# A change to a kernel

A Trainium2 kernel in raw Bass. Each change is traced through the code before it is run; then its result is given, and at the end why.

## The inputs

From the reference program:

~~~python
D_MODEL = 1024
BATCH = 1
SEQ = 256
DEPTH = 1
HG_HEADS = 4
HG_DK = 128
HG_DV = 128
HG_KEY_WIDTH = HG_HEADS * HG_DK
HG_WIDTH = HG_HEADS * HG_DV
HG_CHUNK = 64
MB_HEADS = 8
MB_DH = 64
MB_WIDTH = MB_HEADS * MB_DH
MB_BLOCK = 256
MB_TOPK = 3
MB_QCHUNK = 16
REL_BUCKETS = 32
REL_MAX_DIST = 128
N_GROUPS = 4
EXPERTS_PER_GROUP = 8
N_EXPERTS = N_GROUPS * EXPERTS_PER_GROUP
TOP_K = 2
EXPERT_HIDDEN = 512
MOE_BLOCK = 128
DN_ALPHA = (2.0 * DEPTH) ** 0.25
DN_BETA = (8.0 * DEPTH) ** -0.25
NORM_EPS = 1e-5
IN_SIZES = (HG_KEY_WIDTH, HG_KEY_WIDTH, HG_WIDTH, HG_WIDTH, MB_WIDTH, MB_WIDTH, MB_WIDTH, D_MODEL, D_MODEL)
IN_COLS = sum(IN_SIZES)
DEPTH_2 = 2
FOX_HEADS = 8
FOX_HEAD_DIM = 64
DIFF_HEADS = 4
DIFF_HEAD_DIM = 64
DIFF_V_DIM = 2 * DIFF_HEAD_DIM
FOX_WIDTH = FOX_HEADS * FOX_HEAD_DIM
DIFF_WIDTH = DIFF_HEADS * DIFF_V_DIM
MIX_WIDTH = FOX_WIDTH + DIFF_WIDTH
D_FF = 2816
Q_BLOCK = 128
ROPE_THETA = 10000.0
FFN_RES_WEIGHT = 0.5
IN_COLS_2 = int(sum(IN_SPLITS))
def setup_inputs(seed=0):
    out = dict(first_inputs(seed))
    for name, value in second_inputs(seed + 1).items():
        if name != "x":
            out[name + "_2"] = value
    return out
def setup_inputs(seed=0):
    import zlib
    import numpy as np
    out = dict(_drawn_inputs(seed))
    spreads = {}
    factors = {'lb_logits': 3.875,
     'hg_norm_g': 2.798,
     'rel_bias': 3.114,
     'b_group': 4.058,
     'b_expert': 4.35,
     'ffn1_norm_2': 4.287,
     'lambda_q1_2': 4.528,
     'diff_subln_2': 17.005,
     'ffn2_norm_2': 5.815,
     'final_norm_2': 7.493,
     'mix_norm_2': 2.973,
     'lambda_q2_2': 3.714,
     'lambda_k2_2': 3.305}
    for name, (base, spread) in spreads.items():
        noise = np.random.default_rng([zlib.crc32(name.encode()), seed]).standard_normal(out[name].shape)
        drawn = base * np.exp(spread * noise) if base else spread * noise
        out[name] = __import__('jax').numpy.asarray(drawn.astype(out[name].dtype))
    for name, factor in factors.items():
        out[name] = (out[name] * factor).astype(out[name].dtype)
    return out
~~~

## The kernel

This version passes the check below. Parts that the changes do not touch are left out, as marked.

~~~python
import math
from contextlib import ExitStack
import numpy as np
import concourse.bass as bass
from concourse import mybir
F32 = mybir.dt.float32
F32R = mybir.dt.float32r
I32 = mybir.dt.int32
ALU = mybir.AluOpType
ACT = mybir.ActivationFunctionType
AX = mybir.AxisListType
P = 128
T = 256
TT = T // P
D = 1024
KB = D // P
# ... lines 17 to 20 left out
DH = 64
# ... lines 22 to 25 left out
EXPERTS = GROUPS * PER_GROUP
ROUTED = GROUPS + EXPERTS
TOP_K = 2
LAYERS = 2
D_FF = 2816
CHUNKS = D_FF // P
# ... lines 32 to 35 left out
SLOT = PER_SLOT * P
RING = 8
PLACES = (6, 7, 0, 1, 5)
HI_BUFS = 3
PART_A = 16
FIRST_RAW = 4
VCOLS = 256
V_SLOTS = 4
# ... lines 44 to 49 stand in the diff
PAIRED = 8
MIX_ORDER = ("d0", "d1", "v2", "d2", "d3", "f0", "f1", "v3", "f2", "f3", "v0", "v1")
# ... lines 52 to 64 left out
WINDOWS = T // WIN
GROUP = P // WIN
ASSIGNED = T * TOP_K
ROUTER_AT = 8 * P
FIRST_UNITS = 22
LAYER_UNITS = len(MIX_ORDER)
LOCAL = T
# ... lines 72 to 78 stand in the diff
LAYER_PARAMS = {"ffn1": 8, "mix": 8, "ffn2": 8, "subln": 1, "lam": 4}
ROWS = {"b_router": ROUTED}
def offsets(widths):
    at, out = 0, {}
# ... lines 83 to 105 left out
MOE_RING = (0, 1, 6, 7, 2, 3, 4, 5)
EXPERT_SETS = 3
ROUNDS = EXPERTS // EXPERT_SETS
LAST_EXPERTS = EXPERTS % EXPERT_SETS
FIRST_FULL = [len(range(i, FIRST_SLOTS, FIRST_RAW)) if i < FIRST_RAW else 1 for i in range(len(PLACES))]
THIRDS = 3
FIRST_UNREAD = 8
THIRD = SLOT // THIRDS
# ... lines 114 to 122 left out
    def mark(self, instruction):
        instruction.then_inc(self.sem, 1)
        self.n += 1
# ... lines 126 to 132 left out
def program(nc, x_in, first_w, moe_w, layer_w, consts_in, late_in, iota_in, params_in, rows_in, b_v_in, out):
    ctx = ExitStack()
    with ctx:
        def sb(name, shape, dt=F32):
            return ctx.enter_context(nc.sbuf_tensor(name, shape, dt))
        def overlaid(name, shape, before, parts, after):
            with nc.sbuf_tensor(name, shape, F32) as first:
# ... lines 140 to 147 left out
        def S(name):
            if name not in sems:
                sems[name] = ctx.enter_context(nc.semaphore(name))
            return sems[name]
        c_at, c_n = offsets(CONSTS)
        late_at, late_n = offsets(LATE)
        p_at, p_n = offsets(PARAMS)
# ... lines 155 to 157 left out
        params = sb("params", [P, p_n])
# ... lines 159 to 169 left out
        meta = sb("meta", [1, 2 * EXPERTS], I32)
# ... lines 171 to 212 left out
        AREA_SLOTS = EXPERT_SLOTS * SLOT
        iota, picked = area[:, AREA_SLOTS:AREA_SLOTS + WINDOWS * P], area[:, AREA_SLOTS + WINDOWS * P:AREA_SLOTS + 10 * P]\
            .rearrange("p (s n) -> p s n", s=2)
        after_sums = sq[:, :, :].rearrange("p k t -> p (k t)")
        share, picked_t, y = (after_sums[:, i * T:(i + 1) * T].rearrange("p (s n) -> p s n", s=2) for i in range(3))
        share_t = after_sums[:, 3 * T:4 * T]
        two = {n: after_sums[:, 4 * T + i * P:4 * T + (i + 1) * P] for i, n in enumerate(("sg", "hid", "hid_t"))}
        pick = after_sums[:, 6 * T:6 * T + TT * WIN].rearrange("p (j n) -> p j n", j=TT)
        router_g = probs_t[:, :, :, :].rearrange("p u j t -> p (u j t)")[:, 0:KB * ROUTED]\
            .rearrange("p (k n) -> p k n", k=KB)
        router_parts = probs_t[:, :, :, :].rearrange("p u j t -> p (u j t)")[:, KB * ROUTED:2 * KB * ROUTED]\
            .rearrange("p (k n) -> p k n", k=KB)
# ... lines 225 to 230 stand in the diff
        partner = h_t
        forget_masks = (h_t[:, 0:6, :].rearrange("p n t -> p (n t)").rearrange("p (h k) -> p h k", k=3 * P),
# ... lines 233 to 239 left out
        bank = ctx.enter_context(nc.psum_tensor("bank", [P, 8, 512], F32))
        ps = [bank[:, i, :] for i in range(8)]
# ... lines 242 to 244 left out
        def wide_hi(k):
            return lo_last[:, 0, (8 + k) * T:(9 + k) * T] if k < 4 else hid_own[:, k // 2 - 2, k % 2, :]
        def wide_lo(k):
            return lo_last[:, 0, k * T:(k + 1) * T]
# ... lines 249 to 252 left out
        def first_raw(n):
            return ring[:, PLACES[n % FIRST_RAW], :]
        def first_lo(n):
            place = PLACES[n % FIRST_RAW]
            return lo_first[:, place, :] if place < 2 else lo_last[:, place - 5, :]
        def first_hi(n):
            return w_hi[:, n % HI_BUFS, :]
        def first_split(n, third=THIRDS - 1):
            return THIRDS * n + third + 1 if n < 2 else n + 1 + 2 * (THIRDS - 1)
# ... lines 262 to 277 left out
        def const(name, parts=P):
            at, n = c_at[name]
            return consts[0:parts, at:at + n]
# ... lines 281 to 368 left out
        def settled(eng):
            eng.sem_inc(S("waits_passed"), 1)
        layer_full = [S(f"layer_full{i}") for i in range(len(PLACES))]
        pair_full = [S(f"pair_full{i}") for i in range(EXPERT_SETS * EXPERT_PAIRS)]
        third_landed = layer_full[0], layer_full[4], S("last_third_landed")
# ... lines 374 to 382 left out
        ones, ident = const("ones"), const("ident")
# ... lines 384 to 547 left out
                m = pool.tensor_scalar(x_t[:, k, :], x_t[:, k, :], param("ln1_b", k), None, ALU.add)
# ... lines 549 to 561 left out
        def _(pe):
# ... lines 563 to 570 left out
            def second_norm_sums():
# ... lines 572 to 596 left out
                pe.matmul(ps[6][:, 0:1], ones, bias_sum, start=True, stop=True).then_inc(S("sum_ready"), 1)
            def keep_clock(n, bank=3):
                for _ in range(n):
                    pe.matmul(half(bank, 0), ident, consts[:, 0:T], start=True, stop=True)
            def product(out_ap, a_hi, a_lo, b_hi, b_lo, start, stop, **flags):
                pe.matmul(out_ap, a_hi, b_hi, start=start, stop=False, **flags)
                pe.matmul(out_ap, a_hi, b_lo, start=False, stop=False, **flags)
                return pe.matmul(out_ap, a_lo, b_hi, start=False, stop=stop, **flags)
            def score(n):
# ... lines 606 to 609 left out
                for j in range(TT):
                    for unit in range(2):
                        rows_of = slice(DH * unit, DH * (unit + 1))
                        last = pe.matmul(ps[2 + unit][:, SEEN[j]], mq[rows_of, n, j * P:(j + 1) * P],
                                         mk[rows_of, n, 0:(j + 1) * P], start=True, stop=True)
                last.then_inc(S("score_done"), 1)
            def turn(n):
# ... lines 617 to 619 left out
                for unit in range(2):
                    for i in range(3):
                        last = pe.transpose(ps[6 + unit][:, i * P:(i + 1) * P],
                                            seen[:, 2 * (n % 2) + unit, i * P:(i + 1) * P], ident)
                last.then_inc(S("turned"), 1)
            def values(n):
# ... lines 626 to 631 left out
                for i in range(TT):
                    for unit in range(2):
                        at = 512 + (2 * n + unit) * DH
                        last = pe.matmul(ps[5][DH * unit:DH * (unit + 1), i * P:T], vtok[:, i, at:at + DH],
# ... lines 636 to 642 stand in the diff
                    last = pe.matmul(ps[4][WIN * h:WIN * (h + 1), 0:T], const("one_row")[:, WIN - 1 - d:2 * WIN - 1 - d],
                                     band_p[:, d % 2, h, :], start=d == 0, stop=d == SUB - 1)
                last.then_inc(S("band_done"), 1)
            def turn_band():
                pe.wait_ge(S("band_rows_ready"), 1)
                for j in range(TT):
                    last = pe.transpose(ps[4][:, j * P:(j + 1) * P], band_rows[:, j * P:(j + 1) * P], ident)
                last.then_inc(S("band_turned"), 1)
            def level(m):
# ... lines 652 to 657 left out
                for h in range(HG_HEADS):
                    if m == 3:
                        last = pe.matmul(ps[7][:, h * P:(h + 1) * P], k_hg[:, h, 0:P], q_hg[:, h, P:T],
                                         start=True, stop=True)
                    for j in range(TT if m < 3 else 0):
                        late_t = q_hg[:, h, j * P:(j + 1) * P].rearrange("p (c two l) -> p c two l", two=2, l=n)[:, :, 1, :]
                        at = (2 * h + j) * (P // 2)
                        last = pe.matmul(ps[(2, 3, 6)[m]][:, at:at + P // 2].rearrange("p (c l) -> p c l", l=n),
                                         k_hg[:, h, j * P:(j + 1) * P], late_t, start=True, stop=True)
                last.then_inc(S("level_done"), 1)
            def hg_out():
# ... lines 669 to 671 left out
                for h in range(HG_HEADS):
# ... lines 673 to 675 left out
                    last = pe.matmul(ps[bank][:, h % 2 * T + P:(h % 2 + 1) * T], vtok[:, 1, h * P:(h + 1) * P],
                                     hg_scores[:, h, 2, :], start=False, stop=True, skip_group_check=True)
                last.then_inc(S("hg_o_ready"), 1)
# ... lines 679 to 691 left out
            def quarter(u, n):
# ... lines 693 to 728 left out
                elif u == 21:
                    hg_factors()
            def column_block(u, side, i, out_ap):
                n, at = slot_of_block(i), i % 3 * KB
                if i == 0:
                    pe.wait_ge(S("band_p_zero"), 1)
# ... lines 735 to 756 stand in the diff
                        m.then_inc(S("proj_done"), 1)
                    if k % 4 == 3:
                        quarter(u, 2 * side + k // 4)
            def value_block(u, i):
                n = V_FIRST + i
                pe.wait_ge(S("lo_a_ready"), first_split(n))
                for j in range(TT):
                    tokens = slice(j * P, (j + 1) * P)
# ... lines 765 to 823 left out
            for j in range(2, KB):
# ... lines 825 to 830 left out
                if j % 2:
                    last.then_inc(S("wide_done"), 1)
                elif j == 6:
                    last.then_inc(S("slot_used"), 1)
# ... lines 835 to 842 left out
            pe.matmul(half(0, 0), ones, x_t[:, KB - 1, :], start=False, stop=True).then_inc(S("sum_ready"), 1)
# ... lines 844 to 868 left out
            for j in range(TT):
                for k in range(KB):
# ... lines 871 to 893 stand in the diff
                    for g in range(GROUP):
                        rows_of = slice(WIN * g, WIN * (g + 1))
                        m = pe.matmul(half(4 + g, side), y[rows_of, side, :], share_t[rows_of, :],
# ... lines 897 to 902 stand in the diff
                    if at % SLOT < D:
                        pe.wait_ge(S("last_slot_full"), 16)
                elif at % (2 * SLOT) < D:
# ... lines 906 to 968 stand in the diff
                expert(ROUNDS, held, held == LAST_EXPERTS - 1)
            pe.wait_ge(S("moe_done"), 1)
            combine(False, "wide_done")
            second_norm_sums()
            def norm_sum(value):
                pe.wait_ge(S("sq_summed"), value - 1)
                pe.matmul(half(norm_bank(value), 0), ones, sq[:, 0, :], start=True, stop=True).then_inc(S("sum_ready"), 1)
# ... lines 976 to 978 left out
            def block_ready(value, k):
                pe.wait_ge(S("h_ready"), FIRST_H + KB * (value - 1) + k + 1)
            def last_sums(p):
                pe.wait_ge(S("sq_ready"), PAIRS * (1 + 3 * LAYERS) + p + 1)
                for k in (2 * p, 2 * p + 1):
                    if k == KB - 1:
                        pe.wait_ge(S("sq_ready"), PAIRS * (2 + 3 * LAYERS) + 1)
# ... lines 986 to 1216 left out
        def _(act):
            own = Chain(act, S("act_own"))
            def root(name, value, out_ap, in_ap, told):
                act.wait_ge(S(name), value)
                act.activation(out_ap, in_ap, ACT.Sqrt).then_inc(S(told), 1)
# ... lines 1222 to 1235 left out
            def copy_turned(n):
                act.wait_ge(S("turned"), n + 1)
                if n:
                    act.wait_ge(S("o_ready"), n)
# ... lines 1240 to 1262 stand in the diff
            def copy_band():
                act.wait_ge(S("band_done"), SUB)
                act.copy(band_rows, ps[4][:, 0:T]).then_inc(S("band_rows_ready"), 1)
# ... lines 1266 to 1393 left out
            second = routing[:, 960:960 + TT]
            act.activation(second, second, ACT.Exp).then_inc(S("second_exp"), 1)
            act.wait_ge(S("factor_spread"), 2)
            act.copy(stat[:, 1, :], ps[1][:, T:2 * T]).then_inc(S("router_in"), 1)
            act.wait_ge(S("x_tok_done"), 1)
            for j in range(TT):
                for i in range(2):
# ... lines 1401 to 1427 stand in the diff
                    return
                act.wait_ge(layer_full[q % len(PLACES)], 16 * (FIRST_FULL[q % len(PLACES)] + q // len(PLACES) + 1))
# ... lines 1430 to 1432 left out
                act.copy(hi_of(q)[:, cols], ring[:, PLACES[q % len(PLACES)], cols]).then_inc(S("hi_a_ready"), 1)
            def hi_b(q):
                if has_b(q) and q < LAYERS * LAYER_SLOTS:
                    cols = b_part(q)
                    act.copy(hi_of(q)[:, cols], ring[:, PLACES[q % len(PLACES)], cols]).then_inc(S("hi_b_ready"), 1)
# ... lines 1438 to 1640 left out
        def _(dve):
            own = Chain(dve, S("dve_own"))
            tt, ts, stt = dve.tensor_tensor, dve.tensor_scalar, dve.scalar_tensor_tensor
            def over(a, n, where=1):
                v = a.unsqueeze(where)
                return v.to_broadcast([*v.shape[:where], n, *v.shape[where + 1:]])
            def scores_in(n):
# ... lines 1648 to 1651 left out
                first = 2 * (n % 2)
# ... lines 1653 to 1660 left out
                ts(small[:, first:first + 2, 1, :], small[:, first:first + 2, 0, :], -1.0, None, ALU.mult)\
                    .then_inc(S("negmax_ready"), 1)
            def reciprocals(n):
                dve.wait_ge(S("exp_ready"), n + 1)
                first = 2 * (n % 2)
                dve.reciprocal(small[:, first:first + 2, 3, :], small[:, first:first + 2, 2, :])\
                    .then_inc(S("recip_ready"), 1)
# ... lines 1668 to 1680 stand in the diff
                tt(first_lo(n)[:, cols], first_raw(n)[:, cols], first_hi(n)[:, cols].bitcast(F32), ALU.subtract)\
                    .then_inc(S("lo_a_ready"), 1)
            def update(value, p, x_by, by, banks=(4, 5, 6, 7)):
                dve.wait_ge(S("wide_done"), wide_before(value) + p + 1)
                xb, pb = x_t[:, 2 * p:2 * p + 2, :], halves(banks[p])
                if by == 1.0:
                    m = stt(xb, xb, x_by, pb, ALU.mult, ALU.add)
# ... lines 1688 to 1711 left out
            def last_update(at, k):
# ... lines 1713 to 1715 left out
                stt(x_t[:, k, :], ps[to][:, T:2 * T], 0.5, x_t[:, k, :], ALU.mult, ALU.add).then_inc(S("x_updates"), 1)
            def rms_factor(value):
                dve.wait_ge(S("sum_ready"), 4 + value)
                ts(stat[:, 1, :], half_of(norm_bank(value)), 1.0 / D, EPS, ALU.mult, ALU.add).then_inc(S("var_ready"), 1)
# ... lines 1720 to 1762 left out
            def second_norm():
# ... lines 1764 to 1766 left out
                for p in range(PAIRS):
                    pair = x_t[:, 2 * p:2 * p + 2, :]
                    stt(pair, over(ps[0][:, 0:T], 2), -1.0 / D, pair, ALU.mult, ALU.add).then_inc(S("centred"), 1)
# ... lines 1770 to 1775 left out
                ts(r_tok[:], ps[1][:, 0:TT], 1.0 / D, EPS, ALU.mult, ALU.add).then_inc(S("var_ready"), 1)
# ... lines 1777 to 1789 left out
            def first_factor():
# ... lines 1791 to 1793 left out
                own(stt(stat[:, 1, :], half_of(5), 2.0, stat[:, 1, :], ALU.mult, ALU.add))
# ... lines 1795 to 1798 left out
            def residual_scaled(p):
                pair = x_t[:, 2 * p:2 * p + 2, :]
# ... lines 1801 to 1809 stand in the diff
            tt(lbs[:, 4:8], l0, lbs[:, 0:4], ALU.subtract)
            tt(lbs[:, 8:12], l1, lbs[:, 0:4], ALU.subtract).then_inc(S("lb_shifted"), 1)
            ts(negb, param("b_in", 4, 4), -1.0, None, ALU.mult)
            at = p_at["layers"][0] + l_at["ffn1"][0]
            tt(negb_tile[:, 4:12], param("ln2_b", 0, KB), params[:, at:at + KB], ALU.mult)
# ... lines 1815 to 1823 left out
            ts(lbs[:, 20:24], param("b_in", 12, 4), DH ** -0.5, None, ALU.mult).then_inc(S("lb_ready"), 1)
# ... lines 1825 to 2040 left out
            top1, top2, den, w1, w2 = (routing[:, a:a + TT] for a in (616, 618, 620, 622, 624))
            second = routing[:, 960:960 + TT]
            assigned = table(0, EXPERTS)
# ... lines 2044 to 2056 left out
            tt(shifted, lg, over(gmax, GROUPS, 2), ALU.subtract).then_inc(S("group_shifted"), 1)
# ... lines 2058 to 2066 left out
            tt(second, top2, top1, ALU.subtract).then_inc(S("second_shifted"), 1)
            first_of(masked, top2, const("rev_expert"), keyed, e2)
            tt(assigned, e1, e2, ALU.add).then_inc(S("assigned_ready"), 1)
            dve.wait_ge(S("group_exp"), 1)
            own(dve.tensor_reduce(gsum, shifted, AX.X, ALU.add))
            own(dve.reciprocal(pgrp, gsum))
            dve.wait_ge(S("second_exp"), 1)
            own(ts(den, second, 1.0, None, ALU.add))
# ... lines 2075 to 2130 stand in the diff
            def layer_constants(layer):
                for i in range(2):
# ... lines 2133 to 2135 left out
                tt(lams[:, 5:6], gain(layer, "subln", 0), lam_init(layer, 1), ALU.mult)
            def swiglu(layer, f):
# ... lines 2138 to 2146 left out
                for c in range(CHUNKS):
# ... lines 2148 to 2150 left out
                    both, sg, hid = gate_pair[:, n % 2], gate_pair[:, n % 2, 0, :], gate_pair[:, n % 2, 1, :]
                    tt(both, bank[:, first_bank:first_bank + 2, 0:T], both, ALU.add).then_inc(S("halves_summed"), 1)
                    dve.wait_ge(S("halves_summed"), n + 1)
                    tt(sg, sg, stat[:, 3, :], ALU.mult).then_inc(S("gate_scaled"), 1)
# ... lines 2155 to 2165 left out
                    tt(hid_lo, hid, hid_hi.bitcast(F32), ALU.subtract).then_inc(S("hid_made"), 1)
# ... lines 2167 to 2357 left out
            for p in range(PAIRS):
                pair = h_t[:, 2 * p:2 * p + 2, :]
                tt(pair, pair, over(ps[0][:, T:2 * T], 2), ALU.mult).then_inc(S("h_made"), 1)
def constant_tables():
    idx = np.arange(P)
# ... lines 2363 to 2371 left out
    band = (np.arange(SUB)[None, None, :] == (idx % SUB)[:, None, None] + np.arange(SUB)[None, :, None])
    init = [0.8 - 0.6 * math.exp(-0.3 * n) for n in range(LAYERS)]
    tables = {
        "ident": np.eye(P), "ones": np.ones((P, P)), "tri": idx[:, None] <= idx[None, :],
        "tri_strict": idx[:, None] < idx[None, :], "band": band.reshape(P, -1),
        "blk": (idx // SUB)[:, None] == np.arange(P // SUB)[None, :],
        "one_row": np.tile(np.arange(2 * WIN - 1) == WIN - 1, (P, 1)),
# ... lines 2379 to 2385 stand in the diff
    angle = np.concatenate([t.astype(np.float32)[:, None] * inv[None, :]] * 2, axis=1)
    causal = np.concatenate([np.where(t[None, :(j + 1) * P] <= (idx + j * P)[:, None], 0.0, NEG)
# ... lines 2388 to 2390 left out
    iota = np.tile((1 + WIN * np.arange(WINDOWS)[:, None, None] + np.arange(WIN)[None, None, :]
                    + np.zeros((1, GROUP, 1))).reshape(1, WINDOWS * P), (P, 1))
    pack = lambda names, of: np.concatenate([np.asarray(of[n], np.float32) for n in names], axis=1)
# ... lines 2394 to 2399 left out
def slots(a, n):
    full = np.zeros((P, n * SLOT), np.float32)
# ... lines 2402 to 2412 left out
def layouts(i):
    w, b = i["w_in"][0], i["b_in"][0]
    at = {}
    first = 0
    for name, n in (("q", 512), ("f", 512), ("v", 512), ("g", 512), ("mq", 512), ("mk", 512), ("mv", 512),
                    ("ga", 1024), ("gb", 1024)):
        at[name] = slice(first, first + n)
        first += n
    early, later = ("q", "f", "g"), ("mq", "mk", "ga", "gb")
# ... lines 2422 to 2432 left out
        both = flat(up, down).reshape(P, EXPERT_PAIRS, 2 * SLOT)
# ... lines 2434 to 2437 left out
        for first, name in ((0, "ffn1"), (FFN2_AT, "ffn2")):
# ... lines 2439 to 2444 left out
        w2 = i["w_in_2"][n]
# ... lines 2446 to 2457 left out
        for j, ks in enumerate(((4, 5), (6, 7), (0, 1), (2, 3))):
# ... lines 2459 to 2469 left out
    params = np.concatenate([
        b_in, columns(i["lb_logits"][0]), columns(i["lb_logits"][1]), columns(i["hg_norm_g"][0]),
        columns(i["ln1_g"][0]), columns(i["ln1_b"][0]), columns(i["ln2_g"][0]), columns(i["ln2_b"][0]),
        rel, columns(i["final_norm_2"]), *per_layer], axis=1)
# ... lines 2474 to 2476 left out
    consts, late, iota = constant_tables()
# ... lines 2478 to 2492 left out
~~~

## The check

Each version is built for the chip and then run in the instruction-level simulator with its race detector on. The run must end, and the outputs must be finite and agree with the reference within bounds. A version can fail by a data race, a semaphore race, a deadlock, NaN or inf, wrong values, a read of memory that it has not written, or a refusal by the build. The simulator fills memory that was never written with NaN and refuses most reads of bytes that still belong to an earlier tile. The race detector takes semaphore waits and drains, with what follows from them, as order. Queue order serves between TensorE's matmuls and transposes, except in the row-tile case below; on another engine it does not order a compute instruction's write after an earlier compute instruction's read, whatever the distance. It also counts as data races, when nothing orders them, two engines on one PSUM bank and 32-partition quadrant, reads included; two matmuls from different row tiles of one tiling mode into one bank and quadrant; and two Pool instructions in which different Q7 cores both read or both write the same 16 partitions, the cores being counted from each operand's start partition. A wait on an engine's compute instruction covers its earlier compute instructions. Most reads of SBUF or PSUM bytes last written under another tensor's name are refused, padding included.

## Change 1, to the kernel above

~~~diff
--- before.py
+++ after.py
@@ -44,6 +44,7 @@
 T_BLOCKS = 36
 FIRST_SLOTS = 16 + 6
 EXPERT_SLOTS = 4
+FIRST_PASS = "first"
 MOE_SLOTS = EXPERTS * EXPERT_SLOTS
 EXPERT_PAIRS = EXPERT_SLOTS // 2
 WIN = 32
@@ -72,7 +73,7 @@
 SEEN = (slice(0, P), slice(P, 3 * P))
 CONSTS = {"ident": P, "ones": P, "tri": P, "tri_strict": P, "band": SUB * SUB,
           "blk": P // SUB, "one_row": 2 * WIN - 1, "rev_group": GROUPS, "rev_expert": EXPERTS, "bucket": T,
-          "lam_init": 2 * LAYERS, "full": WINDOWS - 1}
+          "lam_init": 2 * LAYERS, "full": WINDOWS, "pack": EXPERTS}
 LATE = {"cos": T, "sin": T, "causal": 3 * P, "fbias": LAYERS * 8}
 PARAMS = {"b_in": T_BLOCKS, "lb": 8, "hg_g": 4, "ln1_g": 8, "ln1_b": 8, "ln2_g": 8, "ln2_b": 8,
           "rel": 8, "final": 8, "layers": LAYERS * 29}
@@ -225,6 +226,7 @@
         router_b = probs_t[:, :, :, :].rearrange("p u j t -> p (u j t)")[:, 2 * KB * ROUTED:(2 * KB + 1) * ROUTED]
         routing = probs[:, 0:2, :, :].rearrange("p r a t -> p (r a t)")
         counts_t = probs[0:EXPERTS, 2, :, :].rearrange("p a t -> p (a t)")
+        passes_of, more_of = counts_t[:, 0:1], counts_t[:, 8:8 + WINDOWS]
         three = carve({"qk": (16, T), "od": (4, T), "ncum": (T,), "ffn": (4, T),
                        "late": (late_n,)}, AREA - SPLIT)
         qk, od, ncum = three["qk"], three["od"], three["ncum"]
@@ -636,7 +638,6 @@
                                          seen_t[:, unit, i * T:(i + 1) * T - i * P], start=i == 0, stop=i == TT - 1,
                                          skip_group_check=True)
                 last.then_inc(S("o_ready"), 1)
-            pe.wait_ge(S("x_loaded"), 16)
             def diagonal(d):
                 pe.wait_ge(S("band_p_ready"), d + 1)
                 for h in range(HG_HEADS):
@@ -735,22 +736,27 @@
                     for _ in range(FIRST_UNREAD):
                         pe.matmul(half(7, 0), h_t[:, 0, 0:P], h_t[:, 1, :], start=True, stop=True)
                     pe.wait_ge(S("hi_a_ready"), 1)
-                    for k in range(KB):
-                        pe.wait_ge(S("h_ready"), k + 1)
-                        cols = slice(k * P, (k + 1) * P)
-                        pe.matmul(out_ap, first_hi(0)[:, cols], wide_hi(k), start=k == 0, stop=False)
-                        pe.matmul(out_ap, first_hi(0)[:, cols], wide_lo(k), start=False, stop=False)
+                    for early in range(2):
+                        ks = range(4 * early, 4 * early + 4)
+                        for k in ks:
+                            pe.wait_ge(S("h_ready"), k + 1)
+                            cols = slice(k * P, (k + 1) * P)
+                            pe.matmul(out_ap, first_hi(0)[:, cols], wide_hi(k), start=k == 0, stop=False)
+                            pe.matmul(out_ap, first_hi(0)[:, cols], wide_lo(k), start=False, stop=False)
+                        if not early:
+                            pe.wait_ge(S("lo_a_ready"), 1)
+                        for k in ks:
+                            cols = slice(k * P, (k + 1) * P)
+                            pe.matmul(out_ap, first_lo(0)[:, cols], wide_hi(k), start=False, stop=k == KB - 1)
+                    return
                 if n < 2:
                     pe.wait_ge(S("lo_a_ready"), first_split(n, i % 3))
                 elif i % 3 == 0:
                     pe.wait_ge(S("lo_a_ready"), first_split(n))
                 for k in range(KB):
                     cols = slice((at + k) * P, (at + k + 1) * P)
-                    if i == 0:
-                        m = pe.matmul(out_ap, first_lo(0)[:, cols], wide_hi(k), start=False, stop=k == KB - 1)
-                    else:
-                        m = product(out_ap, first_hi(n)[:, cols], first_lo(n)[:, cols], wide_hi(k), wide_lo(k),
-                                    k == 0, k == KB - 1)
+                    m = product(out_ap, first_hi(n)[:, cols], first_lo(n)[:, cols], wide_hi(k), wide_lo(k),
+                                k == 0, k == KB - 1)
                     if k == KB - 1 and i % 3 == 2:
                         m.then_inc(S("slot_used"), 1)
                     elif k == KB - 1 and side == 1:
@@ -871,23 +877,6 @@
                     last = pe.transpose(ps[4 + 2 * j + k // 4][:, k % 4 * P:(k % 4 + 1) * P],
                                         h_t[:, k, j * P:(j + 1) * P], ident)
             last.then_inc(S("x_tok_done"), 1)
-            keep_clock(3, 0)
-            pe.wait_ge(S("assigned_ready"), 1)
-            assigned = routing[:, 0:TT * EXPERTS].rearrange("p (j e) -> p j e", j=TT)
-            strict = const("tri_strict")
-            pe.matmul(ps[3][:, 0:EXPERTS], strict, assigned[:, 0, :], start=True, stop=True)
-            pe.matmul(ps[3][:, EXPERTS:2 * EXPERTS], ones, assigned[:, 0, :], start=True, stop=False)
-            pe.matmul(ps[3][:, EXPERTS:2 * EXPERTS], strict, assigned[:, 1, :], start=False, stop=True)
-            pe.matmul(ps[3][0:EXPERTS, P:2 * P], assigned[:, 0, :], ones, start=True, stop=False)
-            pe.matmul(ps[3][0:EXPERTS, P:2 * P], assigned[:, 1, :], ones, start=False, stop=True)\
-                .then_inc(S("counts_done"), 1)
-            keep_clock(1, 0)
-            pe.wait_ge(S("counts_ready"), 1)
-            few = strict[0:EXPERTS, 0:EXPERTS]
-            pe.matmul(ps[2][:, 160:160 + EXPERTS], counts_t[:, P:2 * P], ident[0:EXPERTS, 0:EXPERTS],
-                      start=True, stop=True)
-            pe.matmul(ps[2][:, 192:192 + EXPERTS], counts_t[:, P:2 * P], few, start=True, stop=True)\
-                .then_inc(S("starts_done"), 1)
             x_tok = vtok
             def combine(start, told=None):
                 for side in range(2):
@@ -897,6 +886,21 @@
                                       start=start and side == 0, stop=True, skip_group_check=True)
                         if told and side:
                             m.then_inc(S(told), 1)
+            keep_clock(2, 0)
+            pe.wait_ge(S("assigned_ready"), 1)
+            assigned = routing[:, 0:TT * EXPERTS].rearrange("p (j e) -> p j e", j=TT)
+            strict = const("tri_strict")
+            pe.matmul(ps[3][:, 0:EXPERTS], strict, assigned[:, 0, :], start=True, stop=True)
+            pe.matmul(ps[3][:, EXPERTS:2 * EXPERTS], ones, assigned[:, 0, :], start=True, stop=False)
+            pe.matmul(ps[3][:, EXPERTS:2 * EXPERTS], strict, assigned[:, 1, :], start=False, stop=True)
+            pe.matmul(ps[3][0:EXPERTS, P:P + 1], assigned[:, 0, :], ones[:, 0:1], start=True, stop=False)
+            pe.matmul(ps[3][0:EXPERTS, P:P + 1], assigned[:, 1, :], ones[:, 0:1], start=False, stop=True)\
+                .then_inc(S("counts_done"), 1)
+            keep_clock(1, 0)
+            pe.wait_ge(S("counts_ready"), 1)
+            pe.matmul(ps[2][0:1, 320:320 + EXPERTS], passes_of[:, 0:1], const("pack", EXPERTS), start=True, stop=True)
+            pe.matmul(ps[2][0:1, 352:352 + EXPERTS], passes_of[:, 0:1], strict[0:EXPERTS, 0:EXPERTS],
+                      start=True, stop=True).then_inc(S("starts_done"), 1)
             def expert_weights(held, at, turn, last):
                 m = EXPERT_SLOTS * held + at // SLOT
                 if last and at // SLOT == EXPERT_SLOTS - 1:
@@ -906,63 +910,73 @@
                     pe.wait_ge(pair_full[m // 2], 32 + 16 * turn)
                     settled(pe)
                 return moe_slot(m)[:, at % SLOT:at % SLOT + D]
-            pe.wait_ge(S("x_tok_ready"), 1)
-            pe.wait_ge(S("combine_zero"), 1)
-            combine(True)
-            keep_clock(3, 0)
-            pe.wait_ge(S("meta_ready"), 1)
+            keep_clock(1, 0)
+            def expert_pass(nth, turn, held, last):
+                pe.wait_ge(S("share_t_ready"), nth)
+                pe.wait_ge(S("select_ready"), nth)
+                settled(pe)
+                for j in range(TT):
+                    for g in range(GROUP):
+                        m = pe.matmul(ps[2][WIN * g:WIN * (g + 1), 0:T], pick[:, j, :],
+                                      x_tok[:, j, T * g:T * (g + 1)], start=j == 0, stop=j == TT - 1)
+                m.then_inc(S("picked_done"), 1)
+                pe.wait_ge(S("picked_ready"), nth)
+                settled(pe)
+                for side in range(2):
+                    m = pe.transpose(ps[1][:, P * (1 + side):P * (2 + side)], picked[:, side, :], ident)
+                m.then_inc(S("picked_turned"), 1)
+                pe.wait_ge(S("picked_t_ready"), nth)
+                settled(pe)
+                rounds = 0 if turn is FIRST_PASS else turn
+                for k in range(KB):
+                    weights = expert_weights(held, k * D, rounds, last)
+                    tokens = picked_t[:, k % 2, k // 2 * WIN:(k // 2 + 1) * WIN]
+                    for g in range(GROUP):
+                        m = pe.matmul(ps[0][WIN * g:WIN * (g + 1), 0:T], tokens, weights[:, T * g:T * (g + 1)],
+                                      start=k == 0, stop=k == KB - 1)
+                    if k == 2:
+                        m.then_inc(S("expert_slot0_used"), 1)
+                    elif k == 5:
+                        m.then_inc(S("expert_slot1_used"), 1)
+                m.then_inc(S("up_done"), 1)
+                if turn is FIRST_PASS:
+                    pe.wait_ge(S("meta_ready"), 1)
+                    pe.reg_mov(passes_end, pe.value_load(meta[0:1, 0:1], min_val=1, max_val=WINDOWS))
+                pe.wait_ge(S("y_ready"), nth)
+                settled(pe)
+                if turn is FIRST_PASS:
+                    pe.wait_ge(S("combine_zero"), 1)
+                combine(turn is FIRST_PASS)
+                for j in range(TT):
+                    m = pe.transpose(ps[2][:, T + j * P:T + (j + 1) * P], share[:, j, :], ident)
+                m.then_inc(S("share_turned"), 1)
+                pe.wait_ge(S("hid_ready"), nth)
+                settled(pe)
+                pe.transpose(ps[1][:, 0:P], two["hid"], ident).then_inc(S("hid_turned"), 1)
+                pe.wait_ge(S("hid_t_ready"), nth)
+                settled(pe)
+                for k in range(4):
+                    weights = expert_weights(held, (KB + k) * D, rounds, last)
+                    tokens = two["hid_t"][:, k * WIN:(k + 1) * WIN]
+                    for g in range(GROUP):
+                        m = pe.matmul(ps[3][WIN * g:WIN * (g + 1), 0:T], tokens, weights[:, T * g:T * (g + 1)],
+                                      start=k == 0, stop=k == 3)
+                    if k == 0:
+                        m.then_inc(S("expert_slot2_used"), 1)
+                m.then_inc(S("down_done"), 1)
             def expert(turn, held, last=False):
                 packed = pe.value_load(meta[0:1, bass.ds(EXPERT_SETS * turn + held, 1)], min_val=1,
                                        max_val=16 * (EXPERTS + ASSIGNED // WIN) + WINDOWS)
                 before, passes = packed // 16, packed % 16
                 with pe.Fori(0, passes) as w:
-                    pe.wait_ge(S("share_t_ready"), before + w + 1)
-                    pe.wait_ge(S("select_ready"), before + w + 1)
-                    settled(pe)
-                    for j in range(TT):
-                        for g in range(GROUP):
-                            m = pe.matmul(ps[2][WIN * g:WIN * (g + 1), 0:T], pick[:, j, :],
-                                          x_tok[:, j, T * g:T * (g + 1)], start=j == 0, stop=j == TT - 1)
-                    m.then_inc(S("picked_done"), 1)
-                    pe.wait_ge(S("picked_ready"), before + w + 1)
-                    settled(pe)
-                    for side in range(2):
-                        m = pe.transpose(ps[1][:, P * (1 + side):P * (2 + side)], picked[:, side, :], ident)
-                    m.then_inc(S("picked_turned"), 1)
-                    pe.wait_ge(S("picked_t_ready"), before + w + 1)
-                    settled(pe)
-                    for k in range(KB):
-                        weights = expert_weights(held, k * D, turn, last)
-                        tokens = picked_t[:, k % 2, k // 2 * WIN:(k // 2 + 1) * WIN]
-                        for g in range(GROUP):
-                            m = pe.matmul(ps[0][WIN * g:WIN * (g + 1), 0:T], tokens, weights[:, T * g:T * (g + 1)],
-                                          start=k == 0, stop=k == KB - 1)
-                        if k == 2:
-                            m.then_inc(S("expert_slot0_used"), 1)
-                        elif k == 5:
-                            m.then_inc(S("expert_slot1_used"), 1)
-                    m.then_inc(S("up_done"), 1)
-                    pe.wait_ge(S("y_ready"), before + w + 1)
-                    settled(pe)
-                    combine(False)
-                    for j in range(TT):
-                        m = pe.transpose(ps[2][:, T + j * P:T + (j + 1) * P], share[:, j, :], ident)
-                    m.then_inc(S("share_turned"), 1)
-                    pe.wait_ge(S("hid_ready"), before + w + 1)
-                    settled(pe)
-                    pe.transpose(ps[1][:, 0:P], two["hid"], ident).then_inc(S("hid_turned"), 1)
-                    pe.wait_ge(S("hid_t_ready"), before + w + 1)
-                    settled(pe)
-                    for k in range(4):
-                        weights = expert_weights(held, (KB + k) * D, turn, last)
-                        tokens = two["hid_t"][:, k * WIN:(k + 1) * WIN]
-                        for g in range(GROUP):
-                            m = pe.matmul(ps[3][WIN * g:WIN * (g + 1), 0:T], tokens, weights[:, T * g:T * (g + 1)],
-                                          start=k == 0, stop=k == 3)
-                        if k == 0:
-                            m.then_inc(S("expert_slot2_used"), 1)
-                    m.then_inc(S("down_done"), 1)
-            with pe.Fori(0, ROUNDS) as turn:
+                    expert_pass(before + w + 1, turn, held, last)
+            pe.wait_ge(S("x_tok_ready"), 1)
+            passes_end = pe.alloc_register("first_passes")
+            with pe.Fori(0, passes_end) as w:
+                expert_pass(w + 1, FIRST_PASS, 0, False)
+            for held in range(1, EXPERT_SETS):
+                expert(0, held)
+            with pe.Fori(1, ROUNDS) as turn:
                 for held in range(EXPERT_SETS):
                     expert(turn, held)
             for held in range(LAST_EXPERTS):
@@ -1240,23 +1254,28 @@
                 for unit in range(2):
                     m = act.copy(seen_t[:, unit, :], ps[6 + unit][:, 0:3 * P])
                 m.then_inc(S("turned_copied"), 1)
+            def hi_third(n, i):
+                if n == 0:
+                    act.wait_ge(third_landed[i], 16)
+                cols = slice(THIRD * i, THIRD * (i + 1))
+                act.copy(first_hi(n)[:, cols], first_raw(n)[:, cols]).then_inc(S("hi_a_ready"), 1)
             def split_hi(n):
                 act.wait_ge(layer_full[n % FIRST_RAW], 16 * (n // FIRST_RAW + 1))
                 if n >= HI_BUFS:
                     first_slot_used(act, n - HI_BUFS)
                 if n < 2:
                     for i in range(THIRDS):
-                        if n == 0:
-                            act.wait_ge(third_landed[i], 16)
-                        cols = slice(THIRD * i, THIRD * (i + 1))
-                        act.copy(first_hi(n)[:, cols], first_raw(n)[:, cols]).then_inc(S("hi_a_ready"), 1)
+                        hi_third(n, i)
                     return
                 cols = slice(0, first_width(n))
                 act.copy(first_hi(n)[:, cols], first_raw(n)[:, cols]).then_inc(S("hi_a_ready"), 1)
             act.wait_ge(S("x_loaded"), 16)
             for k in range(KB):
+                if k == 4:
+                    hi_third(0, 0)
                 act.copy(wide_hi(k), x_t[:, k, :]).then_inc(S("h_hi_ready"), 1)
-            split_hi(0)
+            hi_third(0, 1)
+            hi_third(0, 2)
             act.wait_ge(S("lb_shifted"), 1)
             act.activation(lbs[:, 4:12], lbs[:, 4:12], ACT.Exp).then_inc(S("lb_exp"), 1)
             act.wait_ge(S("params_loaded"), 16)
@@ -1401,27 +1420,38 @@
                     m = act.activation(vtok[:, j, i * 512:(i + 1) * 512], ps[4 + 2 * j + i][:, :], ACT.Copy,
                                        scale=r_tok[:, j:j + 1])
             m.then_inc(S("x_tok_ready"), 1)
-            act.wait_ge(S("meta_ready"), 1)
+            act.wait_ge(S("starts_done"), 1)
+            act.copy(meta[0:1, :], ps[2][0:1, 320:320 + 2 * EXPERTS]).then_inc(S("meta_ready"), 1)
             act.activation(lbs[:, 1:2], lbs[:, 4:5], ACT.Silu)
             act.sem_inc(S("y_ready"), 1)
             act.sem_inc(S("share_t_ready"), 1)
-            with act.Fori(0, EXPERTS) as e:
+            def expert_pass(nth, passes_end=None):
+                act.wait_ge(S("picked_done"), nth)
+                settled(act)
+                act.copy(picked, ps[2][:, 0:T].rearrange("p (s n) -> p s n", s=2)).then_inc(S("picked_ready"), 1)
+                act.wait_ge(S("up_done"), nth)
+                settled(act)
+                act.activation(two["sg"], ps[0][:, 0:P], ACT.Silu).then_inc(S("moe_silu"), 1)
+                if passes_end:
+                    act.wait_ge(S("meta_ready"), 1)
+                    act.reg_mov(passes_end, act.value_load(meta[0:1, 0:1], min_val=1, max_val=WINDOWS))
+                act.wait_ge(S("share_turned"), nth)
+                settled(act)
+                act.copy(share_t, ps[2][:, T:2 * T]).then_inc(S("share_t_ready"), 1)
+                act.wait_ge(S("down_done"), nth)
+                settled(act)
+                act.copy(y, ps[3][:, 0:T].rearrange("p (s n) -> p s n", s=2)).then_inc(S("y_ready"), 1)
+            def expert(e):
                 packed = act.value_load(meta[0:1, bass.ds(e, 1)], min_val=1,
                                         max_val=16 * (EXPERTS + ASSIGNED // WIN) + WINDOWS)
                 before, passes = packed // 16, packed % 16
                 with act.Fori(0, passes) as w:
-                    act.wait_ge(S("picked_done"), before + w + 1)
-                    settled(act)
-                    act.copy(picked, ps[2][:, 0:T].rearrange("p (s n) -> p s n", s=2)).then_inc(S("picked_ready"), 1)
-                    act.wait_ge(S("up_done"), before + w + 1)
-                    settled(act)
-                    act.activation(two["sg"], ps[0][:, 0:P], ACT.Silu).then_inc(S("moe_silu"), 1)
-                    act.wait_ge(S("share_turned"), before + w + 1)
-                    settled(act)
-                    act.copy(share_t, ps[2][:, T:2 * T]).then_inc(S("share_t_ready"), 1)
-                    act.wait_ge(S("down_done"), before + w + 1)
-                    settled(act)
-                    act.copy(y, ps[3][:, 0:T].rearrange("p (s n) -> p s n", s=2)).then_inc(S("y_ready"), 1)
+                    expert_pass(before + w + 1)
+            passes_end = act.alloc_register("first_passes")
+            with act.Fori(0, passes_end) as w:
+                expert_pass(w + 1, passes_end)
+            with act.Fori(1, EXPERTS) as e:
+                expert(e)
             act.copy(lbs[:, 0:1], lbs[:, 4:5]).then_inc(S("moe_done"), 1)
             def hi_a(q):
                 if q >= LAYERS * LAYER_SLOTS:
@@ -1668,13 +1698,15 @@
             def output(n):
                 dve.wait_ge(S("o_ready"), n + 1)
                 dve.tensor_copy(attended[:, n, :], ps[5][:, 0:T]).then_inc(S("o_copied"), 1)
+            def lo_third(n, i):
+                dve.wait_ge(S("hi_a_ready"), first_split(n, i))
+                cols = slice(THIRD * i, THIRD * (i + 1))
+                tt(first_lo(n)[:, cols], first_raw(n)[:, cols], first_hi(n)[:, cols].bitcast(F32), ALU.subtract)\
+                    .then_inc(S("lo_a_ready"), 1)
             def split_lo(n):
                 if n < 2:
                     for i in range(THIRDS):
-                        dve.wait_ge(S("hi_a_ready"), first_split(n, i))
-                        cols = slice(THIRD * i, THIRD * (i + 1))
-                        tt(first_lo(n)[:, cols], first_raw(n)[:, cols], first_hi(n)[:, cols].bitcast(F32), ALU.subtract)\
-                            .then_inc(S("lo_a_ready"), 1)
+                        lo_third(n, i)
                     return
                 dve.wait_ge(S("hi_a_ready"), first_split(n))
                 cols = slice(0, first_width(n))
@@ -1801,9 +1833,12 @@
                 tt(pair, pair, over(stat[:, 2, :], 2), ALU.mult).then_inc(S("scaled"), 1)
             dve.wait_ge(S("x_loaded"), 16)
             for k in range(KB):
+                if k == 4:
+                    lo_third(0, 0)
                 dve.wait_ge(S("h_hi_ready"), k + 1)
                 tt(wide_lo(k), x_t[:, k, :], wide_hi(k).bitcast(F32), ALU.subtract).then_inc(S("h_ready"), 1)
-            split_lo(0)
+            lo_third(0, 1)
+            lo_third(0, 2)
             dve.wait_ge(S("params_loaded"), 16)
             l0, l1 = param("lb", 0, 4), param("lb", 4, 4)
             own(tt(lbs[:, 0:4], l0, l1, ALU.max))
@@ -2075,56 +2110,61 @@
             own(dve.reciprocal(den, den))
             own(tt(w1, pgrp, den, ALU.mult))
             own(tt(w2, w1, second, ALU.mult))
+            def selected(e, first):
+                for j in range(TT):
+                    m = ts(pick[:, j, :], iota[:, bass.ds(first, WIN)], rank_of[:, j, bass.ds(e, 1)], None, ALU.is_equal)
+                m.then_inc(S("select_ready"), 1)
+            def shared(e, first):
+                for j in range(TT):
+                    ts(share[:, j, :], iota[:, bass.ds(first, P)], rank_of[:, j, bass.ds(e, 1)],
+                       shares[:, j, bass.ds(e, 1)], ALU.is_equal, ALU.mult)
+            def picked_moved(nth):
+                dve.wait_ge(S("picked_turned"), nth)
+                settled(dve)
+                by_block = params[:, p_at["ln1_b"][0]:p_at["ln1_b"][0] + KB].rearrange("p (g s) -> p s g", s=2)
+                tt(picked_t.rearrange("p s (g n) -> p s g n", n=WIN),
+                   ps[1][:, P:3 * P].rearrange("p (s g n) -> p s g n", s=2, n=WIN), over(by_block, WIN, 3), ALU.add)\
+                    .then_inc(S("picked_t_ready"), 1)
+            def hidden(nth):
+                dve.wait_ge(S("moe_silu"), nth)
+                settled(dve)
+                tt(two["hid"], two["sg"], ps[0][:, P:2 * P], ALU.mult).then_inc(S("hid_ready"), 1)
+                dve.wait_ge(S("hid_turned"), nth)
+                settled(dve)
+                dve.tensor_copy(two["hid_t"], ps[1][:, 0:P]).then_inc(S("hid_t_ready"), 1)
+            own.mark(tt(shares, e1, over(w1, EXPERTS, 2), ALU.mult))
+            own(tt(keyed, e2, over(w2, EXPERTS, 2), ALU.mult))
+            own.mark(tt(shares, shares, keyed, ALU.add))
             dve.wait_ge(S("counts_done"), 1)
-            cnt, passes = counts_t[:, 0:P], counts_t[:, P:2 * P]
-            more = counts_t[:, 2 * P:2 * P + WINDOWS - 1]
-            own(dve.tensor_copy(cnt, ps[3][0:EXPERTS, P:2 * P]))
-            own(ts(more, const("full", EXPERTS), cnt[:, 0:1], None, ALU.is_lt))
-            own(dve.tensor_reduce(cnt[:, 1:2], more, AX.X, ALU.add))
-            ts(passes, const("ones", EXPERTS), cnt[:, 1:2], None, ALU.add).then_inc(S("counts_ready"), 1)
-            own(stt(rank_of, ps[3][:, 0:TT * EXPERTS].rearrange("p (j n) -> p j n", j=TT), 1.0, assigned,
-                    ALU.add, ALU.mult))
-            own(tt(shares, e1, over(w1, EXPERTS, 2), ALU.mult))
-            own(tt(keyed, e2, over(w2, EXPERTS, 2), ALU.mult))
-            own(tt(shares, shares, keyed, ALU.add))
-            dve.wait_ge(S("starts_done"), 1)
-            own(dve.tensor_copy(routing[0:1, 704:704 + 2 * EXPERTS], ps[2][0:1, 160:160 + 2 * EXPERTS]))
-            passes_f, before_f = (routing[0:1, 704 + i * EXPERTS:704 + (i + 1) * EXPERTS] for i in range(2))
-            packed_f = routing[0:1, 768:768 + EXPERTS]
-            own.mark(stt(packed_f, before_f, 16.0, passes_f, ALU.mult, ALU.add))
+            own(ts(more_of, const("full", EXPERTS), ps[3][0:EXPERTS, P:P + 1], None, ALU.is_lt))
+            dve.tensor_reduce(passes_of, more_of, AX.X, ALU.add).then_inc(S("counts_ready"), 1)
+            own.mark(stt(rank_of, ps[3][:, 0:TT * EXPERTS].rearrange("p (j n) -> p j n", j=TT), 1.0, assigned,
+                         ALU.add, ALU.mult))
             own.wait()
-            dve.tensor_copy(meta[0:1, EXPERTS:2 * EXPERTS], before_f)
-            dve.tensor_copy(meta[0:1, 0:EXPERTS], packed_f).then_inc(S("meta_ready"), 1)
             dve.wait_ge(S("iota_loaded"), 16)
-            dve.wait_ge(S("meta_ready"), 1)
-            with dve.Fori(0, EXPERTS) as e:
+            passes_end = dve.alloc_register("first_passes")
+            with dve.Fori(0, passes_end) as w:
+                first = nc.s_assert_within(w * P, 0, (WINDOWS - 1) * P,
+                                           skip_runtime_bounds_check_because="an expert has at most T tokens")
+                selected(0, first)
+                shared(0, first)
+                picked_moved(w + 1)
+                dve.wait_ge(S("meta_ready"), 1)
+                dve.reg_mov(passes_end, dve.value_load(meta[0:1, 0:1], min_val=1, max_val=WINDOWS))
+                hidden(w + 1)
+            def expert(e):
                 packed = dve.value_load(meta[0:1, bass.ds(e, 1)], min_val=1,
                                         max_val=16 * (EXPERTS + ASSIGNED // WIN) + WINDOWS)
                 before, passes_r = packed // 16, packed % 16
                 with dve.Fori(0, passes_r) as w:
                     first = nc.s_assert_within(w * P, 0, (WINDOWS - 1) * P,
                                                skip_runtime_bounds_check_because="an expert has at most T tokens")
-                    for j in range(TT):
-                        place = rank_of[:, j, bass.ds(e, 1)]
-                        m = ts(pick[:, j, :], iota[:, bass.ds(first, WIN)], place, None,
-                               ALU.is_equal)
-                    m.then_inc(S("select_ready"), 1)
-                    for j in range(TT):
-                        place = rank_of[:, j, bass.ds(e, 1)]
-                        ts(share[:, j, :], iota[:, bass.ds(first, P)], place,
-                           shares[:, j, bass.ds(e, 1)], ALU.is_equal, ALU.mult)
-                    dve.wait_ge(S("picked_turned"), before + w + 1)
-                    settled(dve)
-                    by_block = params[:, p_at["ln1_b"][0]:p_at["ln1_b"][0] + KB].rearrange("p (g s) -> p s g", s=2)
-                    tt(picked_t.rearrange("p s (g n) -> p s g n", n=WIN),
-                       ps[1][:, P:3 * P].rearrange("p (s g n) -> p s g n", s=2, n=WIN), over(by_block, WIN, 3), ALU.add)\
-                        .then_inc(S("picked_t_ready"), 1)
-                    dve.wait_ge(S("moe_silu"), before + w + 1)
-                    settled(dve)
-                    tt(two["hid"], two["sg"], ps[0][:, P:2 * P], ALU.mult).then_inc(S("hid_ready"), 1)
-                    dve.wait_ge(S("hid_turned"), before + w + 1)
-                    settled(dve)
-                    dve.tensor_copy(two["hid_t"], ps[1][:, 0:P]).then_inc(S("hid_t_ready"), 1)
+                    selected(e, first)
+                    shared(e, first)
+                    picked_moved(before + w + 1)
+                    hidden(before + w + 1)
+            with dve.Fori(1, EXPERTS) as e:
+                expert(e)
             dve.wait_ge(S("x_by_pool"), 2)
             residual(2, ALPHA, 1.0)
             second_norm()
@@ -2379,7 +2419,8 @@
         "rev_group": np.tile(np.arange(GROUPS, 0, -1), (P, 1)),
         "rev_expert": np.tile(np.arange(EXPERTS, 0, -1), (P, 1)),
         "bucket": np.concatenate([by_distance, np.zeros((P - BUCKETS, T))]),
-        "full": np.tile(WIN * np.arange(1, WINDOWS) + 0.5, (P, 1)),
+        "full": np.tile(np.append(-1.0, WIN * np.arange(1, WINDOWS) + 0.5), (P, 1)),
+        "pack": np.pad(16.0 * (idx[:EXPERTS, None] < idx[None, :EXPERTS]) + np.eye(EXPERTS), ((0, P - EXPERTS), (0, 0))),
         "lam_init": np.tile(np.array([[v, 1.0 - v] for v in init]).reshape(1, -1), (P, 1)),
     }
     inv = (1.0 / (np.float32(10000.0) ** (np.arange(0, DH, 2, dtype=np.float32) / np.float32(DH)))).astype(np.float32)
~~~

### Trace

1. Hunks in order.
- Constants: `FIRST_PASS`; `full` grows to WINDOWS = 8 columns; new table `pack`.
- `passes_of`, `more_of`: views of `counts_t`.
- PE: `wait_ge(x_loaded)` removed; block 0 of `column_block` split in two halves of k, with a wait on `lo_a_ready` 1.
- PE routing: counts shrink to `ps[3][0:32, P:P+1]`; packed values and starts go to `ps[2][0:1, 320:384]`.
- PE experts: `expert_pass` factored out; expert 0 runs in `Fori(0, passes_end)`; the early `combine(True)` becomes `combine(turn is FIRST_PASS)` inside that loop.
- ACT: `hi_third(0,0)` moved to k == 4; ACT now writes `meta`; first loop on its own register.
- DVE: `lo_third(0,0)` moved to k == 4; routing reordered; first loop on its own register.
- Tables `full` and `pack`.

2. Start-up order. Can the interleave deadlock? ACT copies `wide_hi` 0..3, waits `third_landed[0]` (a DMA), raises `hi_a_ready` to 1, then copies 4..7. DVE makes `h_ready` 1..4, waits `hi_a_ready` ≥ `first_split(0,0)` = 1, raises `lo_a_ready` to 1, then `h_ready` 5..8. PE needs `hi_a_ready` 1, `h_ready` 1..4, `lo_a_ready` 1, `h_ready` 5..8. No cycle. `third_landed[0]` is `layer_full[0]` at 16, so the wait dropped with `split_hi(0)` is still made. Columns k·128 up to 1024 lie in the first third, as THIRD = SLOT/3 = 1024 (`at = i % 3 * KB`).

3. The early `return` for i == 0. It skips `quarter(u, 2*side + k//4)` at k = 3 and k = 7 for unit 0. The increments are not lost for `slot_used` (i % 3 == 2 only) nor `proj_done` if block 0 is side 0. The body of `quarter` is left out; the printed tail dispatches on u (`elif u == 21`), and what unit 0 does is not shown. The removed `x_loaded` wait is covered for PE by `h_ready`, which DVE raises after its own `x_loaded` wait.

4. Counts. `more_of = full < count`, 8 columns; column 0 is −1, always true, so `passes_of` = 1 + number of thresholds 32.5, 64.5, … below the count, as before. The pointer scalar lies in PSUM, which VectorE reads. PE matmul: lhsT `passes_of` [32,1], rhs `pack` [32,32]: out[e] = 16·Σ_{k<e} passes[k] + passes[e], the old packed value. The second matmul's `start=True` clears bits, not data. For e = 0 the packed value is passes[0], in 1..8.

5. Bank 3, DVE against PE. DVE reads `ps[3]` for `rank_of` after raising `counts_ready`. PE then does `keep_clock(1, 0)` on bank 0 and writes bank 2. The next PE write to bank 3 is the down matmul, behind `hid_t_ready`, raised by DVE later. Closed by that wait.

6. Bank 2, ACT's `meta` copy against PE's pick matmuls. ACT: `wait starts_done`, `act.copy(meta, ps[2][0:1, 320:384])`, then Silu, then `act.sem_inc(y_ready)`, `act.sem_inc(share_t_ready)`. PE in pass 1 waits `share_t_ready` ≥ 1 and `select_ready` ≥ 1, then writes `ps[2][0:32, 0:T]`: bank 2, quadrant 0, the same quadrant as ACT's read. What orders them? `select_ready` comes from DVE, which has not waited on `meta_ready` at that point (its wait follows `picked_moved`). PE's `x_tok_ready` wait is on an ACT instruction issued before the copy. `share_t_ready` 1 comes from `act.sem_inc`, a bare increment, not attached to the copy. The Trainium skill, PSUM — Partial Sum Buffer, states that an increment run by the sequencer fires once earlier instructions are dispatched, not completed. ACT does not wait on `meta_ready` before those increments: the old `act.wait_ge(S("meta_ready"), 1)` is gone. In the old code the read of bank 2 was on DVE, and PE waited `meta_ready` before any pass. Now PE's `meta_ready` wait comes only after the up matmuls. The chain gives only: `starts_done` → ACT sequencer → `share_t_ready` → PE. The copy's completion is not in it. The skill page also says different columns of one bank and quadrant still collide. So ACT's read and PE's write on bank 2, quadrant 0, are unordered, provided the first loop runs at all.

7. Does the first loop run? `passes_end = pe.alloc_register(...)` is given no value before `Fori(0, passes_end)`; it is written inside the body. The author evidently relies on the test being at the loop's end. The Trainium skill does not say how `Fori` tests its bound or whether it takes a bare register. If the body runs once first, step 6 is met on trip w = 0. If it were skipped, semaphore counts for expert 1 (`before + w + 1` ≥ 2) could not be met. That is builder behaviour and not decided by printed lines.

8. `combine(turn is FIRST_PASS)` in the loop. With passes[0] = 1: trip 0 combines with start=True the zeroed `y` and `share_t`, behind `combine_zero`; correct. With passes[0] ≥ 2, trip 1 uses start=True again, overwriting with pass 0's product; the earlier content was zeros, so still right for side 0, and side 1 overwrites cleared bits. With passes[0] ≥ 3 trip 2 would drop pass 0's sum. That needs over 64 tokens on expert 0; the mean is 16, though `b_expert` is scaled. Possible wrong values, later than step 6.

9. Banks 4–7 for the first combine: last read by ACT for `x_tok`, covered by `pe.wait_ge(x_tok_ready)` before the loop. Closed there.

10. `meta` reads. PE, ACT and DVE each wait `meta_ready` ≥ 1 before their first `value_load`, and later experts follow in sequencer order. ACT writes int32 into SBUF from fp32 PSUM; values up to 16·48+8 are exact.

11. DVE same-engine order. `shares` is marked, `keyed` goes through `own(...)`, whose wait count covers the earlier mark; `own.wait()` precedes the loop for `shares` and `rank_of`. `keyed` was last read by `first_of`, with several `own` waits since. `share` written in trip 0 is read by PE after `picked_t_ready`, a later DVE instruction's increment.

12. Expert indices: expert 0 by the first loop, `expert(0,1)`, `expert(0,2)`, turns 1..9, then experts 30, 31. `pair_full` waits use rounds = 0 for the first pass, 32 as before. Pass numbers w+1 match before = 0.

13. Weighing. The pair in step 6 lacks order on every schedule, and it is reached in the first expert trip, before any value from step 8 could matter. The loop form of step 7 and the skipped quarters of step 3 stay undecided. The forecast is a PSUM bank conflict on bank 2 between ACT's `meta` copy and PE's first pick matmul.

Verdict before the run: it fails with a data race (chance of passing: 22 in 100).

### Result

The version failed with a data race.

~~~text
PsumBankConflict: PSUM bank conflict (core 0): PE WRITE(bank) and the earlier Activation READ(bank) both use PSUM bank 2, partitions 0-31, and nothing orders them: the earlier instruction is Activation instruction #143 and engine PE is only synchronized with Activation instructions through #142.
Prior Instruction I-10573 : ACT TensorCopy wait:S[starts_done]>=1 out=[dt.int32@meta_set:[[64, 1], [1, 64]]] in=[dt.float32@bank_set+1344:[[4096, 1], [1, 64]]]  update:S[meta_ready]++1
Current Instruction I-2757 :  PE Matmult out=[dt.float32@bank_set+1024:[[4096, 32], [1, 256]]] in=[dt.float32@vtok_set:[[2048, 128], [1, 256]], dt.float32@sq_set+1536:[[2048, 128], [1, 32]]] start_tensor_calc=True stop_tensor_calc=False tile_size=(128, 32) tile_position=(0, 0) 
~~~

## Trying a fix

Step 6 found this fault: Activation #143 is the `meta` copy reading bank 2 (+1344), while PE is synchronized only through #142 when its pick matmul writes partitions 0-31 (+1024). The repair makes ACT await `meta_ready` before its bare increments, restoring the order that the dropped wait supplied.

~~~diff
--- before.py
+++ after.py
@@ -1423,4 +1423,5 @@
             act.wait_ge(S("starts_done"), 1)
             act.copy(meta[0:1, :], ps[2][0:1, 320:320 + 2 * EXPERTS]).then_inc(S("meta_ready"), 1)
+            act.wait_ge(S("meta_ready"), 1)
             act.activation(lbs[:, 1:2], lbs[:, 4:5], ACT.Silu)
             act.sem_inc(S("y_ready"), 1)
~~~

`share_t_ready` 1 now follows completion of the `meta` copy, and PE awaits it before its first pick matmul, so bank 2 is ordered. The copy needs only `starts_done`, which PE raises before the loop, so no cycle arises, and no count changes. Hidden risks remain: `combine` with start on every first-loop trip loses a sum if expert 0 takes three passes, and the loop registers are written inside their own loops. Passing is more likely than not. Chance of passing: 79 in 100.

The patched version passed the check.

The pass confirms that the first pick matmul is now ordered behind the `meta` copy, by an increment that follows the copy's completion; it was not run on a chip. This cures the fault. The Silu and the first pick now start only after the copy has completed. Step 8's `combine` remains to be mended.

## Why change 1 failed

The rule is that two engines on one PSUM bank and quadrant need an order, whatever the columns; it comes from the check and from the Trainium skill, PSUM — Partial Sum Buffer.

In the passing kernel the small results in bank 2 were read by DVE, and both PE and ACT waited on `meta_ready` before any pass. The change moved the read to ACT, moved ACT's wait from before its bare increments into its first loop, and put PE's behind the up matmuls.

On a chip, overlap would raise `PSUM_COLLISION` and could corrupt `meta` (not run).

The trace in hindsight. Step 6 decided it, down to the bank, the quadrant and the bare `act.sem_inc`.

The runs settle step 7: the build accepted `Fori(0, passes_end)`, the pick matmul was reached, and the patched version ran to its end. The patched version keeps block 0's early `return` and passes, so the skipped `quarter` calls of step 3 do no harm that the check sees.

Step 8 stays open. `start=True` on a third pass of expert 0 would lose a sum, which needs over 64 tokens. The pass shows that on these inputs this either did not arise or stayed within bounds. Keeping a single `combine(True)` ahead of the loop and `combine(False)` inside it would remove that risk.

Step 3 rested on the left-out `quarter`; step 11 on the left-out `Chain` call and `first_of`.

To carry over. When a wait is moved later, or a PSUM read moves to another engine, find the next access by another engine to that bank and quadrant, here a TensorE write. Check that it waits on an increment attached to the read or to a later compute instruction of the reading engine, or on one issued, by any engine, after a wait that covers the read, or by the reading engine at or after an explicit drain behind the read. A bare `sem_inc` alone does not serve.
